# A change to a kernel

A Trainium2 kernel in Tile. Each change is traced through the code before it is run; then its result is given, and at the end why.

## The inputs

From the reference program:

~~~python
D_MODEL = 1024
BATCH = 1
SEQ = 256
DEPTH = 2
MIX_WIDTH = D_MODEL
GDN_HEADS = 4
GDN_HEAD_DIM = 128
GDN_WIDTH = GDN_HEADS * GDN_HEAD_DIM
GDN_CONV = 4
GDN_CHUNK = 64
NSA_HEADS = 8
NSA_KV_HEADS = 2
NSA_HEAD_DIM = 64
NSA_WIDTH = NSA_HEADS * NSA_HEAD_DIM
NSA_KV_WIDTH = NSA_KV_HEADS * NSA_HEAD_DIM
CMP_LEN = 32
CMP_STRIDE = 16
CMP_HIDDEN = 2 * NSA_HEAD_DIM
SEL_BLOCK = 64
N_SELECT = 16
WINDOW = 512
Q_BLOCK = 128
ROPE_THETA = 500000.0
ROT_DIM = NSA_HEAD_DIM // 4
D_FF = 2816
N_ADA = 9
NORM_EPS = 1e-6
IN_SIZES = (3 * GDN_WIDTH, GDN_WIDTH, GDN_HEADS, GDN_HEADS,
            NSA_WIDTH, NSA_KV_WIDTH, NSA_KV_WIDTH, NSA_KV_WIDTH,
            NSA_KV_WIDTH, NSA_KV_WIDTH, NSA_KV_WIDTH, 3 * NSA_HEADS)
IN_WIDTH = sum(IN_SIZES)
N_MIXERS = 2
N_META = 16
BLOCK = 128
EPS = 1e-6
NEG_INF = -1e30
FOX_HEADS = 16
FOX_HEAD_DIM = D_MODEL // FOX_HEADS
FOX_IN = 3 * D_MODEL + FOX_HEADS
FOX_FORGET_BIAS = 2.0
HG_HEADS = 8
HG_KEY_DIM = 128
N_GROUPS = 4
TOP_K = 2
def setup_inputs(seed=0):
    out = dict(first_inputs(seed))
    for name, value in second_inputs(seed + 1).items():
        if name != "x":
            out[name + "_2"] = value
    return out
def setup_inputs(seed=0):
    import zlib
    import numpy as np
    out = dict(_drawn_inputs(seed))
    spreads = {}
    factors = {'norm_g': 2.789,
     'gdn_norm_g': 5.031,
     'cmp_pe_k': 4.696,
     'nsa_norm_g': 4.081,
     'fox_norm_2': 3.613,
     'fox_b_f_2': 2.75,
     'fox_q_norm_2': 4.021,
     'fox_k_norm_2': 7.068,
     'hg_norm_2': 3.996,
     'hg_b_f_2': 64.0,
     'hg_lb_logits_2': 2.976,
     'hg_o_norm_2': 14.468,
     'moe_b_grp_2': 23.765,
     'moe_b_rt_2': 16.221,
     'moe_norm_2': 6.003}
    for name, (base, spread) in spreads.items():
        noise = np.random.default_rng([zlib.crc32(name.encode()), seed]).standard_normal(out[name].shape)
        drawn = base * np.exp(spread * noise) if base else spread * noise
        out[name] = jnp.asarray(drawn.astype(out[name].dtype))
    for name, factor in factors.items():
        out[name] = (out[name] * factor).astype(out[name].dtype)
    return out
~~~

## The kernel

This version passes the check below. Parts that the changes do not touch are left out, as marked.

~~~python
import math
from contextlib import ExitStack
import numpy as np
import concourse.bass as bass
from concourse import mybir
F32 = mybir.dt.float32
F32R = mybir.dt.float32r
BF16 = mybir.dt.bfloat16
I32 = mybir.dt.int32
AF = mybir.ActivationFunctionType
OP = mybir.AluOpType
AX = mybir.AxisListType
PSUM = bass.MemoryType.PSUM
P = 128
T1 = 256
T2 = 272
D = 1024
KD = 8
EPS = 1e-6
LN_EXP = "natural_log_exp_and_others"
class Ring:
    def __init__(self, *pools):
        self.slots, self.at = [p for p, n in pools for _ in range(n)], 0
    def next(self):
        p = self.slots[self.at]
        self.at = (self.at + 1) % len(self.slots)
        return p
class Kernel:
    def __init__(self, tc, I, ctx):
        self.tc, self.nc, self.I, self.ctx = tc, tc.nc, I, ctx
        ep = ctx.enter_context
        self.cp = ep(tc.tile_pool(name="const", bufs=1))
        self.hp = ep(tc.tile_pool(name="h", bufs=1))
        self.tp = ep(tc.tile_pool(name="t", bufs=2))
        self.pp = ep(tc.tile_pool(name="ps", bufs=2, space=PSUM))
        self.ahead, self.parts, self.soon, self.sums = [], [], None, {}
        self.uid = 0
    def name(self, s):
        self.uid += 1
        return f"{s}_{self.uid}"
    def tile(self, pool, shape, dt=F32, tag=None, bufs=None):
        kw = {} if bufs is None else {"bufs": bufs}
        return pool.tile(list(shape), dt, name=self.name(tag), tag=tag, **kw)
    def bank(self, tag, bufs=2):
        return self.tile(self.pp, [P, 512], F32, tag=tag, bufs=bufs)
    def pool(self, st, name, n, **kw):
        return st.enter_context(self.tc.tile_pool(name=self.name(name), bufs=n, reuse_waits="tile", **kw))
    def buffers(self, st, raws, ws=0):
        self.raw1 = self.pool(st, "raw", raws), raws
        self.raws = Ring(self.raw1)
        if ws:
            self.split_buffers(st, ws)
    def split_buffers(self, st, ws):
        self.w1 = (self.pool(st, "wh", ws), self.pool(st, "wl", ws)), ws
        self.ws = Ring(self.w1)
    def more(self, st, raws, ws=0):
        new = lambda n, b: self.pool(st, n, b, side="right")
        if raws:
            self.raws = Ring((new("rawx", raws), raws), self.raw1)
        if ws:
            self.ws = Ring(((new("whx", ws), new("wlx", ws)), ws), self.w1)
        st.callback(self.less)
    def less(self):
        self.raws, self.ws = Ring(self.raw1), Ring(self.w1)
    def tables(self, s):
        return self.tc.keep_in_program_order(self.nc.scalar.preload_act_table_set(s)).ins
    def load(self, src, cols):
        return self.ahead.pop(0) if self.ahead else self.fetch(src, cols)
    def fetch(self, src, cols):
        t = self.tile(self.raws.next(), [P, 2048], tag="raw")
        self.fetched = self.nc.sync.dma_start(t[:, :cols], src).ins
        return t[:, :cols]
    def load_ahead(self, srcs):
        self.ahead = [self.load(s, c) for s, c in srcs]
    def consts(self, pool):
        nc, I = self.nc, self.I
        self.cols = [self.tile(p, I[f"cols{b}"].shape, tag="cols") for b, p in enumerate((pool, self.cp))]
        self.cstt = {b: self.tile(p, I[f"cst{b}"].shape, tag=f"cst{b}") for b, p in ((0, pool), (4, self.cp), (1, pool))}
        nc.scalar.dma_start(self.cols[0], I["cols0"])
        self.ones = self.tile(self.cp, [P, P], tag="ones")
        nc.vector.memset(self.ones, 1.0)
        self.eps = self.tile(self.cp, [P, 1], tag="eps")
        nc.vector.memset(self.eps, EPS)
        self.onec = self.ones[:, 0:1]
        self.eps2 = self.tile(self.cp, [P, 1], tag="eps2")
        nc.vector.memset(self.eps2, EPS * EPS)
        self.qsc = self.tile(self.cp, [P, 1], tag="qsc")
        nc.vector.memset(self.qsc, -0.5 * math.log(P))
    def more_consts(self, pool):
        nc, I = self.nc, self.I
        nc.sync.dma_start(self.cols[1], I["cols1"])
        for b in self.cstt:
            nc.sync.dma_start(self.cstt[b], I[f"cst{b}"])
        self.masks(pool, "caus")
        self.sutri = self.tile(self.cp, [P, P], BF16, tag="sutrib")
        self.onesb = self.tile(self.cp, [P, P], BF16, tag="onesb")
        nc.vector.tensor_copy(self.sutri, self.cst("sutri"))
        nc.vector.memset(self.onesb, 1.0)
    def masks(self, pool, key):
        nc = self.nc
        self.identb = self.tile(pool, [P, P], BF16, tag="identb")
        self.caus = self.tile(pool, [P, P], BF16, tag="causb")
        nc.vector.tensor_copy(self.identb, self.cst("ident"))
        nc.vector.tensor_copy(self.caus, self.cst(key))
    def col(self, key, n=1):
        return self.lcol(key, 0, n)
    def split_w(self, raw, n, engine=None):
        nc = self.nc
        if self.parts:
            return self.parts.pop(0)
        return self.new_parts(raw, n, engine)
    def new_parts(self, raw, n, engine=None):
        nc = self.nc
        wh, wl = (self.tile(p, [P, 1024], F32R, tag="w") for p in self.ws.next())
        nc.scalar.activation(wh[:, :n], raw, AF.Copy)
        (engine or nc.vector).tensor_sub(wl[:, :n], raw, wh[:, :n])
        return wh, wl
    def split_ahead(self, srcs, n=None):
        ws = [self.load(s, c) for s, c in srcs]
        todo = [w[:, a:a + 1024] for w in ws for a in range(0, w.shape[1], 1024)]
        self.ahead, self.parts = ws + self.ahead, [self.split_w(w, 1024) for w in todo[:n]]
    def mm3(self, ps, raw, nk, h, T, k0=0, first=True, last=True, engine=None):
        self.products(ps, self.split_w(raw, nk * P, engine), 0, nk, h, T, k0, first, last)
    def products(self, ps, w, w0, nk, h, T, k0=0, first=True, last=True):
        nc = self.nc
        (wh, wl), (hh, hl) = w, h
        for k in range(nk):
            a, b = (t[:, (w0 + k) * P:(w0 + k + 1) * P] for t in (wh, wl))
            nc.tensor.matmul(ps[:, :T], a, hh[:, k0 + k, :T], start=first and k == 0, stop=False)
            nc.tensor.matmul(ps[:, :T], a, hl[:, k0 + k, :T], start=False, stop=False)
            nc.tensor.matmul(ps[:, :T], b, hh[:, k0 + k, :T], start=False, stop=last and k == nk - 1)
    def ss_begin(self):
        self.ss = self.bank("e", 1)
    def ss_add(self, xk, k, T):
        nc = self.nc
        sq = self.tile(self.tp, [P, T2], tag="sq")
        nc.scalar.activation(sq[:, :T], xk, AF.Square)
        nc.tensor.matmul(self.ss[:, :T], self.ones, sq[:, :T], start=k == 0, stop=k == KD - 1)
    def ss_slow(self, xk, k, T, scale=1.0, key="ss"):
        nc, sums = self.nc, self.sums
        if k == 0:
            sums[key] = self.tile(self.tp, [P, T2], tag="rstd")[:, :T]
        sq = self.tile(self.tp, [P, T2], tag="sq")[:, :T] if k else sums[key]
        nc.scalar.activation(sq, xk, AF.Square, scale=scale)
        if 0 < k < KD - 1:
            nc.gpsimd.tensor_add(sums[key], sums[key], sq)
        if k >= KD - 2:
            nc.tensor.matmul(getattr(self, key)[:, :T], self.ones, sums[key] if k < KD - 1 else sq,
                             start=k < KD - 1, stop=k == KD - 1)
    def rstd(self, T, n=D):
        nc = self.nc
        r = self.tile(self.tp, [P, T2], tag="rstd")
        nc.scalar.activation(r[:, :T], self.ss[:, :T], AF.Ln, bias=self.eps, scale=1.0 / n)
        self.scaled = nc.scalar.activation(r[:, :T], r[:, :T], AF.Exp, scale=-0.5).ins
        return r
    def norm_split(self, x, r, gs, shift, T):
        nc = self.nc
        hh = self.tile(self.hp, [P, KD, T2], F32R, tag="hh")
        hl = self.tile(self.hp, [P, KD, T2], F32R, tag="hl")
        for k in range(KD):
            t = self.tile(self.tp, [P, T2 + 16], tag="nrm")
            nc.vector.scalar_tensor_tensor(t[:, :T], x[:, k, :T], gs[:, k:k + 1], r[:, :T], op0=OP.mult, op1=OP.mult)
            if shift is None:
                nc.scalar.activation(hh[:, k, :T], t[:, :T], AF.Copy)
                last = nc.vector.tensor_sub(hl[:, k, :T], t[:, :T], hh[:, k, :T])
            else:
                self.shifted = nc.scalar.activation(hh[:, k, :T], t[:, :T], AF.Identity, bias=shift[:, k:k + 1]).ins
                last = nc.vector.scalar_tensor_tensor(hl[:, k, :T], t[:, :T], shift[:, k:k + 1], hh[:, k, :T],
                                                      op0=OP.add, op1=OP.subtract)
        self.normed = last.ins
        return hh, hl
    def ada_begin(self, pool):
        nc = self.nc
        self.cs = self.tile(pool, [P, D], tag="cs")
        nc.sync.dma_start(self.cs, self.I["c"].partition_broadcast(P))
        nc.scalar.activation(self.cs, self.cs, AF.Silu)
        self.mod = [self.tile(pool, [P, 72], tag=f"mod{l}") for l in range(2)]
    def ada(self, l, t):
        nc = self.nc
        w = self.fetch(self.I["ada_w"][l, t], 2048)
        m = self.mod[l][:, 2 * t:2 * t + 2]
        for i in range(2):
            wi = w[:, i * D:(i + 1) * D]
            nc.vector.tensor_tensor_reduce(wi, wi, self.cs, scale=1.0, scalar=0.0, op0=OP.mult, op1=OP.add,
                                           accum_out=m[:, i:i + 1])
        nc.vector.tensor_add(m, m, self.lcol("ada_b", l, 72)[:, 2 * t:2 * t + 2])
    def fill_plan(self, items, steps):
        self.fill_items, self.fill_n, self.fill_steps, self.fill_at = list(items), len(items), steps, 0
    def fill(self):
        self.fill_at += 1
        while self.fill_items and (self.fill_n - len(self.fill_items)) * self.fill_steps < self.fill_at * self.fill_n:
            with self.tc.issue_after(self.normed):
                self.ada(*self.fill_items.pop(0))
    def fill_rest(self):
        while self.fill_items:
            self.ada(*self.fill_items.pop(0))
    def mod_vec(self, l, i):
        nc = self.nc
        m = self.mod[l]
        gs = self.tile(self.tp1, [P, KD], tag="gs")
        o, g = (3 * i + 1) * 8, self.lcol("norm_g", 3 * l + i, 8)
        for a in range(0, KD, 2):
            nc.vector.scalar_tensor_tensor(gs[:, a:a + 2], m[:, o + a:o + a + 2], 1.0, g[:, a:a + 2],
                                           op0=OP.add, op1=OP.mult)
        return gs, m[:, 3 * i * 8:(3 * i + 1) * 8], m[:, (3 * i + 2) * 8:(3 * i + 3) * 8]
    def ffn(self, l, i, h, x, gate, final=None):
        nc, I = self.nc, self.I
        T = T1
        with ExitStack() as st:
            fp = st.enter_context(self.tc.tile_pool(name=self.name("ffn"), bufs=1, reuse_waits="tile"))
            ah = self.tile(fp, [P, 22, T], F32R, tag="ah")
            al = self.tile(fp, [P, 22, T], F32R, tag="al")
            lead = []
            for f in range(22):
                if (l, i, f) == (0, 0, 0):
                    lead = [(self.bank("ab"[a % 2]), w) for a, w in enumerate(self.lead)]
                    for k in range(KD):
                        for ps, w in lead:
                            self.products(ps, w, k, 1, h, T, k, k == 0, k == KD - 1)
                if lead:
                    g, u = (lead.pop(0)[0] for _ in range(2))
                else:
                    w = self.load(I["ffn_w_in"][l, i, f], 2048)
                    if self.soon and f == 4:
                        with self.tc.issue_after(self.fetched):
                            self.soon()
                        self.soon = None
                    g, u = self.bank("a"), self.bank("b")
                    with ExitStack() as sw:
                        if (l, i) == (0, 0):
                            sw.enter_context(self.tc.issue_after(self.normed))
                            sw.enter_context(self.tc.issue_after(self.shifted))
                        self.mm3(g, w[:, 0:1024], KD, h, T)
                        self.mm3(u, w[:, 1024:2048], KD, h, T)
                s = self.tile(self.tp1, [P, T], tag="silu")
                nc.scalar.activation(s, g[:, :T], AF.Silu)
                nc.vector.tensor_mul(s, s, u[:, :T])
                nc.scalar.activation(ah[:, f, :], s, AF.Copy)
                nc.vector.tensor_sub(al[:, f, :], s, ah[:, f, :])
                self.fill()
            self.tables(LN_EXP)
            hg = self.tile(self.tp1, [P, KD], tag="hg")
            nc.vector.tensor_scalar_mul(hg, gate, 0.5)
            self.ss_begin()
            if final is not None:
                self.ss2 = self.bank("c")
            for m in range(KD):
                ps = self.bank("a")
                for hf in range(2):
                    w = self.load(I["ffn_w_out"][l, i, m, hf], 1408)
                    for k0, nk in ((0, 6), (6, 5)):
                        self.mm3(ps, w[:, k0 * P:(k0 + nk) * P], nk, (ah, al), T, hf * 11 + k0,
                                 hf + k0 == 0, hf == 1 and k0 == 6)
                nc.vector.scalar_tensor_tensor(x[:, m, :T], ps[:, :T], hg[:, m:m + 1], x[:, m, :T], op0=OP.mult, op1=OP.add)
                self.ss_slow(x[:, m, :T], m, T)
                if final is not None:
                    g = final[:, m:m + 1]
                    self.ss_slow(x[:, m, :T], m, T, g, "ss2")
                    nc.vector.tensor_scalar_mul(x[:, m, :T], x[:, m, :T], g)
                self.fill()
    def rope_tables(self, pool):
        nc = self.nc
        cosF = self.tile(pool, [P, T1], tag="cosF")
        sinF = self.tile(pool, [P, T1], tag="sinF")
        with self.tc.tile_pool(name="rope", bufs=1) as rp:
            pi = self.tile(rp, [P, T1], I32, tag="pi")
            nc.sync.dma_start(pi, self.I["pos"].partition_broadcast(P))
            ang = self.tile(rp, [P, T1], tag="ang")
            nc.vector.tensor_copy(ang, pi)
            nc.vector.tensor_scalar_mul(ang, ang, self.col("invf"))
            for dst, turn in ((sinF, 0.0), (cosF, 0.25)):
                n = self.tile(rp, [P, T1], tag="turns")
                r = self.tile(rp, [P, T1], tag="angr")
# ... lines 274 to 284 left out
    def cst(self, key, n=P):
        b, o = CST[key]
        return self.cstt[b][:, o:o + n]
    def block_consts(self, b, pool):
        t = self.tile(pool, self.I[f"cst{b}"].shape, tag=f"cst{b}")
        self.tc.keep_in_program_order(self.nc.scalar.dma_start(t, self.I[f"cst{b}"]))
        self.cstt[b] = t
    def mm(self, out, lhsT, rhs, start=True, stop=True):
        return self.nc.tensor.matmul(out, lhsT, rhs, start=start, stop=stop)
    def lcol(self, key, l, n):
        b, o = COLS[key]
        return self.cols[b][:, o + l * n:o + (l + 1) * n]
    def mix(self, l, h, x, gate, cosF, sinF):
        nc, I, mm, tile, bank = self.nc, self.I, self.mm, self.tile, self.bank
        T = T1
        TT, STT, TS, ACT = (nc.vector.tensor_tensor, nc.vector.scalar_tensor_tensor,
                            nc.vector.tensor_scalar, nc.scalar.activation)
        ident, ones = self.cst("ident"), self.ones
        with ExitStack() as st:
# ... lines 304 to 314 left out
            def project(i):
                key = order[i]
                if i % 2 == 0:
                    n = min(2, len(order) - i) * 1024
                    proj["w"] = self.load(I["mix_w_in"][l, i // 2][:, :n], n)
                w = proj["w"][:, (i % 2) * 1024:(i % 2) * 1024 + 1024]
                ps = bank("a")
                self.mm3(ps, w, KD, h, T)
                return ps
# ... lines 324 to 349 left out
            def late(*a, **kw):
                with self.tc.issue_after(pin):
                    ACT(*a, **kw)
            sg = tile(mp, [P, 2, 32], tag="sg")
# ... lines 354 to 357 left out
            def gdn():
# ... lines 359 to 383 left out
                for a in range(4):
# ... lines 385 to 390 left out
                    late(r, ss, AF.Ln, bias=self.eps)
                    ACT(r, r, AF.Exp, scale=-0.5, bias=self.qsc if a < 2 else 0.0)
                    v = qkv[:, 2 * a:2 * a + 2, :].rearrange("p a b -> p (a b)")
                    nc.vector.tensor_mul(v, v, r)
# ... lines 395 to 399 left out
                for p in range(2):
# ... lines 401 to 403 left out
                    R = bank("b")
# ... lines 405 to 414 left out
                for p in range(2):
# ... lines 416 to 419 left out
                    R = bank("b")
# ... lines 421 to 423 left out
                    L = bank("c")
                    for hd in range(4):
                        mm(L[:, hd * P:(hd + 1) * P], qkv[:, 4 + hd, cs], kb[:, hd, :])
                    LT = tile(gp, [P, 4, P], tag="LT", bufs=2)
# ... lines 428 to 439 left out
                def scores(p):
                    cs = slice(p * P, (p + 1) * P)
                    at = bank("b")
                    for hd in range(4):
                        mm(at[:, hd * P:(hd + 1) * P], qkv[:, 4 + hd, cs], qkv[:, hd, cs])
                    attn[p] = decT[:, 4 * p:4 * p + 4, :]
                    TT(attn[p], v4(at), attn[p], op=OP.mult)
                    TT(qkv[:, 0:4, cs], qkv[:, 0:4, cs], eg[:, 4 * p:4 * p + 4, :], op=OP.mult)
                def by_token(p):
                    cs = slice(p * P, (p + 1) * P)
                    kps, vps = bank("b"), bank("c")
                    for hd in range(4):
                        nc.tensor.transpose(kps[:, hd * P:(hd + 1) * P], qkv[:, 4 + hd, cs], ident)
                        nc.tensor.transpose(vps[:, hd * P:(hd + 1) * P], qkv[:, 8 + hd, cs], ident)
                    kbg, kg, vb = (tile(self.lp, [P, 4, P], tag=s, bufs=2) for s in ("kbg", "kg", "vb"))
                    bc = lambda c: c.unsqueeze(2).to_broadcast([P, 4, P])
                    TT(kbg, v4(kps), bc(kbs[:, 4 * p:4 * p + 4]), op=OP.mult)
                    TT(kg, v4(kps), bc(kgs[:, 4 * p:4 * p + 4]), op=OP.mult)
                    TT(vb, v4(vps), bc(sg[:, p, 0:4]), op=OP.mult)
                    tok[p] = (kbg, kg, vb)
                along = {1: lambda: scores(0), 2: lambda: scores(1), 3: lambda: by_token(0), 4: lambda: by_token(1)}
                for lv in range(1, 6):
                    for p in range(2):
                        CT = tile(gp, [P, 4, P], tag="CT", bufs=2)
# ... lines 464 to 467 left out
                        X = tile(gp, [P, 4, P], tag="X", bufs=2)
# ... lines 469 to 482 left out
                S = tile(self.lp, [P, 4, P], tag="S")
# ... lines 484 to 493 left out
                for ch in range(4):
# ... lines 495 to 509 left out
                    if ch < 3:
# ... lines 511 to 513 left out
                        if ch == 0:
                            nc.vector.tensor_copy(f4(S), sp)
                        else:
                            for hd in range(4):
                                e = eg[:, 4 * p + hd, o + 63:o + 64]
                                STT(S[:, hd, :], S[:, hd, :], e, sp[:, hd * P:(hd + 1) * P], op0=OP.mult, op1=OP.add)
            steps, left = gdn(), [GDN_MAX]
            def beside(n):
                for _ in range(n):
                    if left[0]:
                        left[0] -= 1
                        next(steps)
            attention = self.nsa(l, nm, jp, project, nsa, sg, cosF, sinF, beside)
            js.close()
# ... lines 528 to 543 left out
            done = 0
            for n, _ in enumerate(steps):
                if n in ATT:
                    attend(done)
# ... lines 548 to 564 left out
            def out(c, hf):
                w = self.load(I["mix_w_out"][l, c, hf], 2048)
                for a in range(2):
                    parts = self.split_w(w[:, a * 1024:(a + 1) * 1024], 1024)
                    for b in range(2):
                        self.products(acc[2 * a + b], parts, 4 * b, 4, (yh, yl), T, 4 * hf, hf == 0, hf == 1)
                        if hf:
                            m = 4 * c + 2 * a + b
                            STT(x[:, m, :T], acc[2 * a + b][:, :T], gate[:, m:m + 1], x[:, m, :T], op0=OP.mult, op1=OP.add)
                            self.ss_slow(x[:, m, :T], m, T)
# ... lines 575 to 583 left out
    def nsa(self, l, mp, jp, project, nsa, sg, cosF, sinF, beside):
        nc, I, mm, tile, bank = self.nc, self.I, self.mm, self.tile, self.bank
        T = T1
        TT, STT, ACT = nc.vector.tensor_tensor, nc.vector.scalar_tensor_tensor, nc.scalar.activation
        ident = self.cst("ident")
        KC, VC, KS, VS, KW, VW = range(6)
        def rope(c):
            ps = bank("d", 1)
            mm(ps[:, :T], self.cst("rot"), nsa[:, c, :])
            t = tile(jp, [P, T], tag="rt", bufs=2)
            TT(t, ps[:, :T], sinF, op=OP.mult)
            TT(nsa[:, c, :], nsa[:, c, :], cosF, op=OP.mult)
            TT(nsa[:, c, :], nsa[:, c, :], t, op=OP.add)
        def inputs(c):
            ps = project(17 + c)
            ACT(nsa[:, c, :], ps[:, :T], AF.Copy, scale=0.125 if c >= 6 else 1.0)
            if c not in (VC, VS, VW):
                rope(c)
            beside(STEPS[0])
# ... lines 603 to 605 left out
        for s, c in enumerate((KC, VC)):
# ... lines 607 to 611 left out
            A = tile(jp, [P, 16, 30], tag="cmpA")
# ... lines 613 to 631 left out
        KB = tile(jp, [P, 30], tag="KB")
# ... lines 633 to 637 left out
        E = tile(jp, [P, 4, 32], tag="cmpE")
# ... lines 639 to 644 left out
        VB = tile(mp, [P, 8, 64], tag="VB")
# ... lines 646 to 656 left out
        PC = tile(jp, [P, 2, 4, 32], tag="PC")
# ... lines 658 to 685 left out
        PT = tile(mp, [P, T], tag="PTc")
# ... lines 687 to 730 left out
    def fox(self, norm, x, xs):
        nc, I, mm, tile, bank = self.nc, self.I, self.mm, self.tile, self.bank
        T = T2
        TT, STT, ACT = nc.vector.tensor_tensor, nc.vector.scalar_tensor_tensor, nc.scalar.activation
        ident, ones = self.cst("ident"), self.ones
        BL = [(0, 16), (16, P), (16 + P, P)]
        with ExitStack() as st:
            self.split_buffers(st, 4)
            op = self.pool(st, "foxo", 1)
# ... lines 740 to 772 left out
            def project(j):
                qk = []
                for i, nm in enumerate("qkv"):
# ... lines 776 to 781 left out
                    if i < 2:
# ... lines 783 to 788 left out
                        ACT(r[:, :T], r[:, :T], AF.Exp, scale=-0.5)
                        STT(t, ps[:, :T], gq if i == 0 else self.col("fox_k"), r[:, :T], op0=OP.mult, op1=OP.mult)
                        qk.append(t)
                    else:
                        ACT(t, ps[:, :T], AF.Copy)
                        vp = bank("e", 1)
# ... lines 795 to 844 left out
    def out_proj(self, l, w_dram, h, x):
        nc, T = self.nc, T2
        self.ss_begin()
        self.lgp = self.bank("d", 1)
        for m in range(KD):
            if m % 2 == 0:
                w = self.load(w_dram[m // 2], 2048)
            ps = self.bank("a")
            self.mm3(ps, w[:, (m % 2) * 1024:(m % 2) * 1024 + 1024], KD, h, T)
            nc.vector.tensor_add(x[:, m, :], ps[:, :T], x[:, m, :])
            self.route_add(l, m, x)
    def decay_bounds(self, pool):
        nc, ACT, TT = self.nc, self.nc.scalar.activation, self.nc.vector.tensor_tensor
        lb, l1, nbf = (self.tile(self.rp, [P, 8], tag=t) for t in ("lb", "l1", "nbf"))
        e0, e1, s = (self.tile(pool, [P, 8], tag=t) for t in ("lbe0", "lbe1", "lbs"))
# ... lines 860 to 874 left out
    def before_experts(self, xs):
        self.rawx = self.pool(xs, "rawx", RAWX, side="right"), RAWX
    def hgrn(self, x, xs):
        nc, I, mm, tile, bank = self.nc, self.I, self.mm, self.tile, self.bank
        T = T2
        TT, STT, TS, ACT = (nc.vector.tensor_tensor, nc.vector.scalar_tensor_tensor,
# ... lines 881 to 883 left out
        with ExitStack() as st:
# ... lines 885 to 892 left out
            r = self.rstd(T)
            with self.tc.issue_after(self.scaled):
                self.split_ahead([(I["hg_w_in"][0], 2048)], 1)
            h = self.norm_split(x, r, self.col("hg_n", KD), None, T)
            def project(u):
                if u % 2 == 0:
                    cur["w"] = self.load(I["hg_w_in"][u // 2], 2048)
                ps = bank("a")
                self.mm3(ps, cur["w"][:, (u % 2) * 1024:(u % 2) * 1024 + 1024], KD, h, T,
                         engine=nc.gpsimd if u % 8 == HG_POOL else None)
                return ps
            lb, l1, nbf = self.decays
            bf = self.col("hg_bf", 8)
            BL = [(0, C0), (C0, P), (C0 + P, P)]
# ... lines 907 to 909 left out
            def silu(out, ps):
                t = tile(gp, [P, T], tag="hs", bufs=2)
                ACT(t, ps, AF.Exp, scale=-1.0)
                ACT(t, t, AF.Ln, bias=self.onec)
                ACT(t, t, AF.Exp, scale=-1.0)
                TT(out, ps, t, op=OP.mult)
# ... lines 916 to 994 left out
            def heads(pr, f, k, b, q, sg, vts):
# ... lines 996 to 1000 left out
                for lv, hb in enumerate((64, 32, 16, 8, 4, 2, 1, 0)):
                    n = 64 if hb else P
                    s4 = bank("b")[:, 0:4 * n].rearrange("p (a b) -> p a b", a=4)
                    t0 = C0
                    if hb:
                        t0 = 0 if hb < C0 else C0
                        W = tile(gp, [P, 2, T], tag="hW", bufs=2)[:, :, t0:]
                        level(W, hb, slice(t0, T), f, k, b, q)
                        if t0 == 0:
                            nc.gpsimd.tensor_copy(W0[:, :, lv - 2, :], W[:, :, 0:C0])
                    for i in range(2):
                        for c in range(2):
                            o = s4[:, 2 * i + c, :]
                            cs = slice(C0 - t0 + c * P, C0 - t0 + (c + 1) * P)
                            if hb:
                                mm(o.rearrange("p (n c) -> p n c", c=hb), W[:, i, cs],
                                   W[:, i, cs].rearrange("p (n w c) -> p n w c", w=2, c=hb)[:, :, 1, :])
                            else:
                                mm(o, k[:, i, C0 + c * P:C0 + (c + 1) * P], q[:, i, C0 + c * P:C0 + (c + 1) * P])
                    if hb >= 16:
                        for r in range(0, P, 2 * hb):
                            ACT(pm[r:r + hb, :, r + hb:r + 2 * hb], s4[r:r + hb, :, r // 2:r // 2 + hb], AF.Copy)
                    elif hb:
                        half = lambda a: a.rearrange("p a (n w c) -> p a n w c", w=2, c=hb)[:, :, :, 1, :]
                        full = lambda a: a.rearrange("p a (n c) -> p a n c", c=hb)
                        nc.vector.copy_predicated(half(pm), full(msk(lv, 64)), full(s4))
                    else:
                        nc.vector.copy_predicated(pm, msk(lv, P), s4)
                for i in range(2):
# ... lines 1030 to 1055 left out
                    nc.vector.tensor_sub(ol[:, hd, :], r, oh[:, hd, :])
            with self.tc.issue_after(self.scaled):
                nxt = inputs(0)
            for pr in range(4):
# ... lines 1060 to 1066 left out
    def routers(self, pool):
        nc = self.nc
        self.wr = self.tile(pool, [P, 2, KD, 36], tag="wr")
        self.tc.keep_in_program_order(nc.scalar.dma_start(self.wr, self.I["moe_w_rt"]))
    def router_gains(self):
        nc = self.nc
        for l in range(2):
            for k in range(KD):
                nc.vector.tensor_scalar_mul(self.wr[:, l, k, :], self.wr[:, l, k, :], self.lcol("moe_n", l, KD)[:, k:k + 1])
    def route_add(self, l, m, x):
        nc, T = self.nc, T2
        xm = x[:, m, :]
        if m == 0:
            big = [self.tile(self.hp, [P, KD, T2], F32R, tag=t).rearrange("p a b -> p (a b)") for t in ("hh", "hl")]
# ... lines 1081 to 1083 left out
        y = self.tile(self.tp, [P, T2 + 16], tag="nrm")
# ... lines 1085 to 1087 left out
        if m % 4 == 0:
            self.tk = self.tk + [self.bank(t) for t in "cbb"] if m else [self.bank(t) for t in "bbc"]
        tk, c = self.tk[m // 4 * 3:], slice((m % 4) * P, (m % 4 + 1) * P)
        for a in range(2):
# ... lines 1092 to 1094 left out
        if m == 3:
            self.xg = self.tile(self.rp, [P, KD, 4, 64], tag="xg")
# ... lines 1097 to 1099 left out
    def route(self, l, mp):
        nc, I, mm, tile, bank = self.nc, self.I, self.mm, self.tile, self.bank
        T = T2
        TT, STT, TS, ACT = (nc.vector.tensor_tensor, nc.vector.scalar_tensor_tensor,
# ... lines 1104 to 1108 left out
        R = {}
# ... lines 1110 to 1128 left out
        def top(v, n, key, tag, oh=None, same=OP.is_equal):
            m, c = t3(1, tag + "m")[:, :, 0], t3(1, tag + "c")[:, :, 0]
            oh = t3(n, tag + "o") if oh is None else oh
            nc.vector.tensor_reduce(m, v, axis=AX.X, op=OP.max)
            TT(oh, v, bc(m, n), op=OP.is_equal)
            TT(oh, oh, row(key, n), op=OP.mult)
            nc.vector.tensor_reduce(c, oh, axis=AX.X, op=OP.max)
            TT(oh, oh, bc(c, n), op=same)
            return m, oh
# ... lines 1138 to 1145 left out
        def rows(b):
            for a in range(3):
                hi, lo = (t[a][b] if a == 2 else t[a][:, b * 512:(b + 1) * 512] for t in xt)
                src = self.tk[3 * b + 2][:, 0:P] if a == 2 else self.tk[3 * b + a] if b else self.half[:, a, :]
                y = t3(P, "ry", r=1)[:, 0, :] if a == 2 else spare[:, a, :]
                ACT(y, src, AF.Copy, scale=rcol[:, a:a + 1])
                ACT(hi, y, AF.Copy)
                nc.gpsimd.tensor_sub(lo, y, hi)
# ... lines 1154 to 1158 left out
        E = tile(mp, [P, 6, 32], tag="rE")
# ... lines 1160 to 1165 left out
        for i in range(3):
            for i2 in range(i + 1):
                n = TB[i2][1]
                before = sutri8.rearrange("p a b -> p (a b)") if i2 == 2 else self.sutri if i2 == i else self.onesb
                mm(rk[:, i * 32:i * 32 + 32], before[:n], mb[:n, i2, :], i2 == 0, i2 == i)
        for i, (s0, n) in enumerate(TB):
# ... lines 1172 to 1251 left out
    def moe(self, l, x, ahead, done):
        with ExitStack() as st:
            pool = lambda n, b=1: self.tc.tile_pool(name=self.name(n), bufs=b, reuse_waits="tile")
            self.mp = st.enter_context(pool("moe"))
            with ExitStack() as xs:
                self.raws = Ring(self.rawx, self.raw1, (self.pool(xs, "rawy", RAWY, side="right"), RAWY))
                xs.callback(self.less)
                with pool("route") as rp:
                    R, pt, last, rest = self.route(l, rp)
                    up = self.up_products(l, R)
                    gs, end = up(0, pt=pt)
                    with self.tc.issue_after(end.ins), self.tc.issue_after(self.gathered):
                        rest()
                with pool("exp") as ep:
                    self.experts(l, x, R, up, gs, ep, ahead, done)
    def select(self, R, b):
        nc, i256 = self.nc, self.cst("i256", 256)
        pt = self.tile(self.mp, [P, 3, 256], F32R, tag="pt")
        for a in range(3):
            nc.vector.tensor_scalar(pt[:, a, :], i256, R["kb"][:, a, b:b + 1], None, op0=OP.is_equal)
            last = nc.vector.scalar_tensor_tensor(pt[:, a, :], i256, R["kb"][:, 3 + a, b:b + 1], pt[:, a, :],
                                                  op0=OP.is_equal, op1=OP.add)
        return pt, last
    def pair(self):
        return self.bank("d", 1), self.bank("e", 1)
    def by_token(self, ps, k, sel):
        for i in range(2):
            for a in range(2):
                self.mm(ps, self.xt[i][a][:, k * P:(k + 1) * P], sel[:, a, :], i + a == 0, False)
        r = slice(k % 4 * 32, k % 4 * 32 + 16)
        for i in range(2):
            self.mm(ps, self.xt[i][2][k // 4][r], sel[r, 2, :], False, i == 1)
    def up_products(self, l, R):
# ... lines 1285 to 1287 left out
        def gather(b, pt, k):
            ps = bank("de"[k % 2], 1)
            self.by_token(ps[:, 0:256], k, pt)
            t = self.xg[:, k]
            out = t.rearrange("p e s -> p (e s)")
            if k % 2:
                self.gathered = nc.vector.tensor_copy(out, ps[:, 0:256]).ins
            else:
                ACT(out, ps[:, 0:256], AF.Copy)
            xg[b, k] = t
# ... lines 1298 to 1318 left out
    def experts(self, l, x, R, up, gs, mp, ahead, done):
        nc, I, mm, tile, bank = self.nc, self.I, self.mm, self.tile, self.bank
        T = T2
        TT, STT, TS, ACT = (nc.vector.tensor_tensor, nc.vector.scalar_tensor_tensor,
# ... lines 1323 to 1325 left out
        def down(e, aT):
            Y = bank("b")
# ... lines 1328 to 1343 left out
        def combine(ys, m, ps=None):
            ps = ps or self.pair()
            n = 2 * len(ys)
            for j, (y, q) in enumerate((y[p], y[2]) for y in ys for p in range(2)):
                for i in range(2):
                    r = slice(64 * i, 64 * i + 64)
                    mm(ps[i][:, :T], y[r, m * P:(m + 1) * P], q[r], j == 0, j == n - 1)
            for i in range(2):
                TT(x[:, m + 4 * i, :], ps[i][:, :T], x[:, m + 4 * i, :], op=OP.add)
        groups = [2] * 15 + [1, 1]
        ys, prev = [], self.act(gs)
        for e in range(1, 32):
            gs, _ = up(e, todo)
            ys.append(down(e - 1, prev))
            prev = self.act(gs)
            if len(ys) == groups[0]:
                todo = [lambda m=m, ys=ys: combine(ys, m) for m in range(4)]
                ys = []
                groups.pop(0)
        for t in todo:
            t()
        with self.tc.issue_after(self.acted):
            self.tables(LN_EXP)
        ys = [down(31, prev)]
        self.raws = Ring(self.raw1)
        self.load_ahead(ahead)
        for m, t in enumerate(("aa", "cc", "db", "eb")):
            combine(ys, m, [bank(s, 1 if s in "de" else 2) for s in t])
        self.ss = bank("a")
        done()
        n = RAW - len(ahead)
        self.raws = Ring((self.rawx[0], 8 - n), (self.raw1[0], n))
        self.overflow(l, x, R, done)
    def act(self, gs):
        nc, mp = self.nc, self.mp
        ps = self.bank("c")
        for f in range(4):
            nc.tensor.transpose(ps[:, f * P:(f + 1) * P], gs[:, f * P:(f + 1) * P], self.cst("ident"))
        pv = ps.rearrange("p (f s) -> p f s", f=4)
        a = self.tile(mp, [P, 4, 64], tag="aT")
        self.acted = nc.scalar.activation(a, pv[:, :, 0:64], AF.Silu).ins
        nc.vector.tensor_mul(a, a, pv[:, :, 64:128])
        return a
    def overflow(self, l, x, R, done):
        nc, I, mm, tile, bank, mp = self.nc, self.I, self.mm, self.tile, self.bank, self.mp
        T = T2
        TT, TS = nc.vector.tensor_tensor, nc.vector.tensor_scalar
# ... lines 1391 to 1393 left out
        with self.tc.For_i(0, cnt, 1) as j:
# ... lines 1395 to 1416 left out
            G, Y = bank("a"), bank("b")
# ... lines 1418 to 1436 left out
            for m in range(4):
                ps = self.pair()
                for i in range(2):
                    r = slice(64 * i, 64 * i + 64)
                    mm(ps[i][:, :T], y[r, m * P:(m + 1) * P], q[r])
                for i in range(2):
                    TT(x[:, m + 4 * i, :], ps[i][:, :T], x[:, m + 4 * i, :], op=OP.add)
            nc.vector.tensor_scalar_add(R["ok"], R["ok"], -64.0)
            done()
            self.tables(LN_EXP)
COLS = {}
CST = {}
RAW = 6
AHEAD = 2
HG_AHEAD = 3
RAWX = 7
RAWY = 5
MIX_RAW = 1
MIX_W = 1
LEAD = (1, 2)
FILL_LAG = 10
STEPS = (1, 2)
GDN_MAX = 9
ATT = (4, 10)
HG_POOL = 7
WARM = 30
YB = 2
TB = [(0, P), (P, P), (2 * P, 16)]
MAGIC = 12582912.0
TWO_PI = (6.28125, 0.0019350051879882812, 3.019916050561733e-07)
NEG = -1e30
def constants():
    t = np.arange(P)
    same = (t[:, None] // 64) == (t[None, :] // 64)
    le = t[:, None] <= t[None, :]
    parts = {b: [] for b in range(6)}
    n = {b: 0 for b in range(6)}
    def add(key, a, b=2):
        CST[key] = (b, n[b])
        n[b] += a.shape[1]
        parts[b].append(a.astype(np.float32))
# ... lines 1478 to 1513 left out
    add("H16", h16.reshape(P, 80), 3)
    rowc = lambda v: np.broadcast_to(np.asarray(v, np.float64)[None, :], (P, len(v)))
    add("desc4", rowc(4 - np.arange(4)))
    add("desc32", rowc(32 - np.arange(32)))
# ... lines 1518 to 1521 left out
    add("sid", 64 * np.arange(32)[None, :] + (t % 64)[:, None] + 1)
    return {f"cst{b}": np.ascontiguousarray(np.concatenate(p, 1)) for b, p in parts.items()}
def layout(inputs):
    A = {}
    f = lambda a: np.ascontiguousarray(np.asarray(a))
    colv = ([], [])
    def col(key, a, b=1):
        COLS[key] = b, sum(c.shape[1] for c in colv[b])
        colv[b].append(np.asarray(a))
# ... lines 1531 to 1548 left out
    cat = lambda fn: np.concatenate([fn(l) for l in L2], 1)
    g = {k: np.asarray(v) for k, v in inputs.items()}
    col("conv", cat(lambda l: g["gdn_conv_w"][l].reshape(4, 12, P).transpose(2, 1, 0).reshape(P, 48)), 0)
    rows = lambda v: np.broadcast_to(v[None, :], (P, v.shape[0]))
# ... lines 1553 to 1555 left out
    col("nsa_g", cat(lambda l: np.tile(g["nsa_norm_g"][l], 2)[:, None]), 0)
# ... lines 1557 to 1573 left out
    for i, ix in enumerate(idx):
        src = g["mix_w_in"][:, :, small if ix is None else ix].reshape(2, KD, P, -1).transpose(0, 2, 1, 3)
        wi[:, i, :, :, :src.shape[-1]] = src
    A["mix_w_in"] = f(wi.reshape(2, 14, 2, P, 1024).transpose(0, 1, 3, 2, 4).reshape(2, 14, P, 2048))
# ... lines 1578 to 1584 left out
    col("fox_q", np.tile(g["fox_q_norm_2"][0], 2)[:, None])
    col("fox_k", np.tile(g["fox_k_norm_2"][0], 2)[:, None])
# ... lines 1587 to 1614 left out
def program(tc, I, out):
    with ExitStack() as ctx:
        K = Kernel(tc, I, ctx)
        nc = tc.nc
        xp = ctx.enter_context(tc.tile_pool(name="x", bufs=1))
        x = K.tile(xp, [P, KD, T2], tag="x")
        x1 = x[:, :, 16:]
        some = lambda l, a, b: [(l, t) for t in range(a, b)]
        xp2 = ctx.enter_context(tc.tile_pool(name="c2", bufs=1))
        with ExitStack() as ctx1:
            rp = ctx1.enter_context(tc.tile_pool(name="rope_t", bufs=1))
            K.tp1 = ctx1.enter_context(tc.tile_pool(name="t1", bufs=2))
            plan = {(0, 0): some(0, 8, 32), (0, 2): some(0, 32, 36) + some(1, 0, 12),
                    (1, 0): some(1, 12, 32), (1, 2): some(1, 32, 36)}
            K.buffers(ctx1, 3, 2)
            for subs in ([(0, 0)], [(0, 1)], [(0, 2), (1, 0)], [(1, 1)], [(1, 2)]):
                with ExitStack() as st:
# ... lines 1632 to 1637 left out
                        K.consts(rp)
                        cosF, sinF = K.rope_tables(rp)
                        K.tables(LN_EXP)
                        K.ss_begin()
                        for k in range(KD):
                            K.ss_add(x1[:, k, :], k, T1)
                        lead = K.lead = []
                        for t in range(4):
                            K.ada(0, 4 + t)
                            K.ada(0, t)
                            if t in LEAD:
                                w = K.fetch(I["ffn_w_in"][0, 0, LEAD.index(t)], 2048)
                                lead += [K.new_parts(w[:, a:a + 1024], 1024, nc.gpsimd) for a in (0, 1024)]
                    for l, i in subs:
                        if mixer:
                            K.split_ahead([(I["mix_w_in"][l, 0], 2048)])
                        elif (l, i) != (0, 0):
                            K.split_ahead([(I["ffn_w_in"][l, i // 2, f], 2048) for f in range(AHEAD)])
                        gs, shift, gate = K.mod_vec(l, i)
                        h = K.norm_split(x1, K.rstd(T1), gs, shift, T1)
                        K.fill_plan(plan.get((l, i), []), 28)
                        if (l, i) == (0, 0):
                            K.tables("silu_and_others")
                            K.fill_at, K.fill_steps = -FILL_LAG, 28 - FILL_LAG
                            K.soon = lambda: (K.more_consts(rp), nc.sync.dma_start(x[:, :, 0:16], I["meta"]))
                        if mixer:
                            K.mix(l, h, x1, gate, cosF, sinF)
                        else:
                            K.ffn(l, i // 2, h, x1, gate, K.col("final", KD) if (l, i) == (1, 2) else None)
                        K.fill_rest()
                        if (l, i) == (0, 2):
                            with tc.issue_after(K.normed):
                                K.router_gains()
                    if subs[0] == (1, 1):
                        rm = K.tile(xp2, [P, 16], tag="rm")
                        sq = K.tile(K.tp, [P, T2], tag="sq")[:, 0:P]
                        nc.scalar.activation(sq.rearrange("p (k t) -> p k t", k=KD), x[:, :, 0:16], AF.Square)
                        ss = K.bank("c")
                        for k in range(KD):
                            K.mm(ss[:, 0:16], K.ones, sq[:, 16 * k:16 * k + 16], k == 0, k == KD - 1)
                        nc.scalar.activation(rm, ss[:, 0:16], AF.Ln, bias=K.eps, scale=1.0 / D)
                        nc.scalar.activation(rm, rm, AF.Exp, scale=-0.5)
                    if subs[0] == (0, 0):
                        K.block_consts(2, xp2)
                        K.routers(xp2)
        K.buffers(ctx, RAW)
        K.rp = ctx.enter_context(tc.tile_pool(name="rows", bufs=1))
        r1 = K.rstd(T1)
        r = K.tile(K.tp, [P, T2], tag="rstd")
        nc.vector.tensor_copy(r[:, 0:16], rm)
        rt = r[:, 16:]
        u = K.tile(K.tp, [P, T2], tag="sq")[:, :T1]
# ... lines 1690 to 1693 left out
        def first():
            h = K.norm_split(x, r, K.col("fox_n", KD), None, T2)
            for k in range(KD):
                nc.vector.tensor_mul(x1[:, k, :], x1[:, k, :], r1[:, :T1])
            return h
        def squares():
            for i in range(KD):
                k = i // 2 + i % 2 * 4
                K.ss_add(x[:, k, :], k, T2)
        def store():
            for m in range(4):
                nc.sync.dma_start(out[:, m::4, :], x[:, m::4, 16:])
        with ExitStack() as xs:
            K.fox(first, x, xs)
            K.moe(0, x, [(I["hg_w_in"][u], 2048) for u in range(HG_AHEAD)], squares)
        with ExitStack() as xs:
            K.hgrn(x, xs)
            K.moe(1, x, [], store)
def kernel(**inputs):
# ... lines 1713 to 1715 left out
    A = layout(inputs)
    nc = bacc.Bacc("TRN2", target_bir_lowering=False, num_devices=1)
    I = {k: nc.dram_tensor(f"in_{k}", v.shape, mybir.dt.from_np(v.dtype), kind="ExternalInput").ap() for k, v in A.items()}
    out = nc.dram_tensor("out_0", (P, KD, T1), F32, kind="ExternalOutput").ap()
    with tile.TileContext(nc, schedule_with_timeline_sim=True) as tc:
        program(tc, I, out)
    r = run_bass_kernel_spmd(nc, [{f"in_{k}": v for k, v in A.items()}], core_ids=[0])
    y = r.results[0]["out_0"]
    return np.ascontiguousarray(y.transpose(2, 1, 0).reshape(1, T1, D))
~~~

## The check

Each version is built for the chip and then run in the instruction-level simulator with its race detector on. The run must end, and the outputs must be finite and agree with the reference within bounds. A version can fail by a data race, a semaphore race, a deadlock, NaN or inf, wrong values, a read of memory that it has not written, or a refusal by the build. The simulator fills memory that was never written with NaN and refuses most reads of bytes that still belong to an earlier tile. Tile gives a tile its slot at its first write; tiles of one tag take their slots in the order in which the code first writes them, while other ready work may be reordered; a deadlock over slots is found when the kernel is built.

## Change 1, to the kernel above

~~~diff
--- before.py
+++ after.py
@@ -184,8 +184,8 @@
             nc.vector.tensor_tensor_reduce(wi, wi, self.cs, scale=1.0, scalar=0.0, op0=OP.mult, op1=OP.add,
                                            accum_out=m[:, i:i + 1])
         nc.vector.tensor_add(m, m, self.lcol("ada_b", l, 72)[:, 2 * t:2 * t + 2])
-    def fill_plan(self, items, steps):
-        self.fill_items, self.fill_n, self.fill_steps, self.fill_at = list(items), len(items), steps, 0
+    def fill_plan(self, items, steps, lag=0):
+        self.fill_items, self.fill_n, self.fill_steps, self.fill_at = list(items), len(items), steps, -lag
     def fill(self):
         self.fill_at += 1
         while self.fill_items and (self.fill_n - len(self.fill_items)) * self.fill_steps < self.fill_at * self.fill_n:
@@ -234,7 +234,7 @@
                         self.mm3(u, w[:, 1024:2048], KD, h, T)
                 s = self.tile(self.tp1, [P, T], tag="silu")
                 nc.scalar.activation(s, g[:, :T], AF.Silu)
-                nc.vector.tensor_mul(s, s, u[:, :T])
+                self.mid = nc.vector.tensor_mul(s, s, u[:, :T]).ins
                 nc.scalar.activation(ah[:, f, :], s, AF.Copy)
                 nc.vector.tensor_sub(al[:, f, :], s, ah[:, f, :])
                 self.fill()
@@ -1454,7 +1454,9 @@
 MIX_RAW = 1
 MIX_W = 1
 LEAD = (1, 2)
-FILL_LAG = 10
+FILL_LAG = {(0, 0): 10, (0, 2): 0, (1, 0): 0, (1, 2): 0, (0, 1): 0, (1, 1): 0}
+FILL_TO = {(0, 0): 28, (0, 2): 28, (1, 0): 28, (1, 2): 20, (0, 1): 1, (1, 1): 1}
+X = 0
 STEPS = (1, 2)
 GDN_MAX = 9
 ATT = (4, 10)
@@ -1655,18 +1657,17 @@
                             K.split_ahead([(I["ffn_w_in"][l, i // 2, f], 2048) for f in range(AHEAD)])
                         gs, shift, gate = K.mod_vec(l, i)
                         h = K.norm_split(x1, K.rstd(T1), gs, shift, T1)
-                        K.fill_plan(plan.get((l, i), []), 28)
+                        K.fill_plan(plan.get((l, i), []), FILL_TO[l, i] - FILL_LAG[l, i], FILL_LAG[l, i])
                         if (l, i) == (0, 0):
                             K.tables("silu_and_others")
-                            K.fill_at, K.fill_steps = -FILL_LAG, 28 - FILL_LAG
                             K.soon = lambda: (K.more_consts(rp), nc.sync.dma_start(x[:, :, 0:16], I["meta"]))
                         if mixer:
                             K.mix(l, h, x1, gate, cosF, sinF)
                         else:
                             K.ffn(l, i // 2, h, x1, gate, K.col("final", KD) if (l, i) == (1, 2) else None)
                         K.fill_rest()
-                        if (l, i) == (0, 2):
-                            with tc.issue_after(K.normed):
+                        if (l, i) == (1, 2):
+                            with tc.issue_after(K.mid):
                                 K.router_gains()
                     if subs[0] == (1, 1):
                         rm = K.tile(xp2, [P, 16], tag="rm")
~~~

### Trace

1. The diff, hunk by hunk.
- Hunk 1: `fill_plan` gains `lag=0` and sets `fill_at = -lag`. Python state only: `fill_items`, `fill_n`, `fill_steps`, `fill_at`.
- Hunk 2: the `tensor_mul(s, s, u[:, :T])` in `ffn` is recorded as `self.mid`. Same instruction, tile tag "silu", PSUM tag "b".
- Hunk 3: `FILL_LAG` becomes a dict; `FILL_TO` and `X = 0` are new globals.
- Hunk 4: `fill_plan` gets `FILL_TO - FILL_LAG` and `FILL_LAG`; the override for (0, 0) goes; `router_gains()` moves from sub (0, 2) after `K.normed` to sub (1, 2) after `K.mid`. It touches `self.wr` (tag "wr", pool `xp2`, [128, 2, 8, 36]) and the "moe_n" columns.

2. Keys and values. The loop visits (0,0), (0,1), (0,2), (1,0), (1,1), (1,2); both dicts hold all six keys. Old against new as (steps, start):
- (0,0): old (18, -10); new 28-10 = 18, start -10. Identical.
- (0,2), (1,0): old (28, 0); new (28, 0). Identical.
- (0,1), (1,1): `plan.get` gives `[]`; `while self.fill_items and ...` stops at the empty list, and steps is only multiplied, never a divisor. No instruction arises.
- (1,2): old (28, 0); new (20, 0). This is the only altered fill.
Between the new `fill_plan` and the removed override stood only `K.tables`, with no `fill()`, so setting the values earlier changes nothing. The removed line carried no wait.

3. Fill in (1,2). Items are `some(1, 32, 36)`, n = 4. An item issues while done × steps < at × 4, with at = f + 1.
- Old, steps 28: t=32 at at=1; t=33 at 28 < 32, at=8; t=34 at 56 < 60, at=15; t=35 at 84 < 88, at=22, that is f=21.
- New, steps 20: t=32 at at=1 (f=0); t=33 at 20 < 24, at=6 (f=5); t=34 at 40 < 44, at=11 (f=10); t=35 at 60 < 64, at=16 (f=15).
These write `self.mod[1][:, 64:72]`. `mod_vec(1, 2)` returns as gate `m[:, 64:72]`. Is the gate read before it is written? The read is `tensor_scalar_mul(hg, gate, 0.5)` after the 22 trips; the last write is traced at f=15, before it. Each item is popped once, so `tensor_add(m, m, ada_b)` runs once per pair of columns. The sources `self.cs`, `ada_w` and `cols` are all written in sub (0,0). Shift and scale, columns 48:64 (t=24..31), come from the unchanged plan of (1,0).

4. Slots of tag "raw". `ada` calls `self.fetch`, which takes `self.raws.next()`. Can the earlier fetches close a cycle over slots? With `AHEAD = 2`, f=0 and f=1 pop prefetched tiles, which `split_ahead` has already split before the norm. From f=2 on, `load` fetches w, and both `mm3` calls split it (`activation(wh...)`, `tensor_sub(wl...)`) before `self.fill()` ends the trip. At f=5, 10 and 15 every earlier raw tile therefore has all its readers traced before the new fetch, so its slot wait points only at earlier instructions. The ada tile's own readers, the two `tensor_tensor_reduce`, need only the fetch, `cs` and the edge to `self.normed`, all earlier. The number of fetches in the sub is the same as before, 2 + 20 + 4 + 16, so the ring ends at the same position. The size of the extra ring is set in lines of `program` that are left out; the argument holds for any size.

5. `self.mid`. `ffn` runs in (1,2) just before the use, so `K.mid` is the multiply of f=21 in that call, a Vector instruction. `.ins` is taken from a Vector builder's result as in `self.normed = last.ins`. `router_gains` traces 16 `nc.vector.tensor_scalar_mul`, on the same engine, each given an ordering edge to `mid`. Could that edge close a cycle? `mid` depends on Silu and the matmuls into `u`; none reads `wr`. The edges run from later-traced to earlier-traced instructions only.

6. Who writes the operands of `router_gains` first? `self.wr` is loaded by `nc.scalar.dma_start(self.wr, self.I["moe_w_rt"])` in `K.routers(xp2)` at the end of sub (0,0); Tile places the wait on that DMA, since the multiply reads the tile. `xp2` is entered on `ctx` and outlives `ctx1`. The scalar `lcol("moe_n", l, KD)[:, k:k + 1]` lies in `cols[0]` (pool `rp`, alive until `ctx1` closes) or `cols[1]` (pool `cp`, loaded by `more_consts` at f=4 of the first ffn); the `col` call for it is left out, and both tiles are written and alive at (1,2). Operands are fp32 SBUF, [128, 36] slices with a [128, 1] scalar, all starting at partition 0: unchanged and legal on Vector.

7. Is the scaling done once, and before the first use? `(l, i) == (1, 2)` is true on one trip only, the last, and `router_gains` loops over both l, so each slice `wr[:, l, k, :]` is scaled once. The readers belong to routing: `route_add` is called from `out_proj`, and `route` from `moe`, reached through `K.fox(first, x, xs)` and `K.moe(0, ...)`, traced after `ctx1` closes. The lines that read `wr` are left out. No printed line of `ffn` or `mix` reads it, and no routing call is made inside the loop over subs, so the printed readers' callers all follow the scaling in trace order and get a read-after-write wait.

8. Neighbours on Vector. After `mid` come `tensor_sub(al[:, 21, :], ...)`, `hg`, and the splits for `ffn_w_out`. The 16 multiplies may fall among them. They touch disjoint slices of `wr`, and none reads another's output. The Trainium skill, VectorE: DVE Perf Modes, describes a hang that needs an instruction with two SBUF tensor inputs starting in different quadrants; these have one tensor and a scalar, both from partition 0, and the neighbours in `ffn` start at partition 0 too. No PSUM bank is touched, so accumulation groups "a", "e" and "c" are unaffected. The ada instructions at f=5, 10, 15 work in place on their raw tile and on `mod`.

9. The global `X = 0`. The printed `X = tile(gp, [P, 4, P], tag="X", bufs=2)` is a local of `gdn` and shadows it; `AX.X` is an attribute. Does it overwrite an earlier global? The printed module lines define none by that name. No tile or pool is added, so no space sum is needed.

10. Weighing. Values are unchanged; only the trace positions of three ada items and of 16 multiplies move. No fault was found. The riskiest new access is the in-place scaling of `self.wr`, now late: it is closed by `if (l, i) == (1, 2)` lying inside `ctx1`, ahead of `K.fox` and `K.moe`. Next is the gate read, closed by t=35 issuing at f=15. A residual possibility is a scheduling deadlock from lines left out. The version should pass.

Verdict before the run: it passes the check (chance of passing: 92 in 100).

### Result

The version passed the check.

## Why change 1 passed

A near version read memory that it had not written, or went out of bounds:

~~~text
RuntimeError: Attempt to read data for sbuf tensor mod1_10_103 (id: 9) accessed memory that's partially uninitialized
~~~

From that version to this one:

~~~diff
--- before.py
+++ after.py
@@ -1455,5 +1455,6 @@
 MIX_W = 1
 LEAD = (1, 2)
-FILL_LAG = {(0, 0): 12, (0, 2): 0, (1, 0): 0, (1, 2): 0}
+FILL_LAG = {(0, 0): 10, (0, 2): 0, (1, 0): 0, (1, 2): 0, (0, 1): 0, (1, 1): 0}
+FILL_TO = {(0, 0): 28, (0, 2): 28, (1, 0): 28, (1, 2): 20, (0, 1): 1, (1, 1): 1}
 X = 0
 STEPS = (1, 2)
@@ -1657,5 +1658,5 @@
                         gs, shift, gate = K.mod_vec(l, i)
                         h = K.norm_split(x1, K.rstd(T1), gs, shift, T1)
-                        K.fill_plan(plan.get((l, i), []), 30 - FILL_LAG[l, i] if (l, i) in plan else 30, FILL_LAG.get((l, i), 0))
+                        K.fill_plan(plan.get((l, i), []), FILL_TO[l, i] - FILL_LAG[l, i], FILL_LAG[l, i])
                         if (l, i) == (0, 0):
                             K.tables("silu_and_others")
~~~

The fragile place is the fill schedule in sub (1, 2): items t=32..35 write `self.mod[1][:, 64:72]`, the gate, and `tensor_scalar_mul(hg, gate, 0.5)` reads it right after the 22 trips of the f loop. The rule comes from the code: `fill()` runs once a trip, and an item is traced only when done × steps < at × n, so every item that writes the gate must issue by at = 22. An item traced after the read gives the read nothing to wait on.

`FILL_TO` keeps this right: 20 for (1, 2) issues t=35 at 60 < 64, at=16. The earlier kernel's 28 was just enough: 84 < 88, at=22.

The near version passed `30 - FILL_LAG[l, i]`, 30 steps for (1, 2). t=35 needs 90 < 4 × at, so at=23, reached only in the `ffn_w_out` loop, after `hg`. Columns 70:72 were unwritten at the read, which fits "mod1_10_103 ... partially uninitialized"; the message names the tile, not the instruction, but of the printed reads of `self.mod[1]` only the one into `hg` in (1, 2) is traced ahead of its writer. Sub (1, 0) would fit too, but there the last gate item, t=11 of (0, 2)'s plan, issues at 450 < 464, at=29 of 30, in time.

On a chip. No chip run of this version is shown, and a pass in the simulator leaves that open.

The trace in hindsight. Step 3 decided it: it counted the issue points in (1, 2) (at = 1, 6, 11, 16) and set the last against the read by `hg`; these recount correctly. One detail of step 3 is false: it lists `ada_w` among the sources written in sub (0, 0), but `ada_w` is an input in DRAM that the kernel only reads; the conclusion does not depend on it. 

Step 3 tested the gate for (1, 2) only; the other subs were closed by step 2 as unchanged. Steps 4, 6 and 7 rested partly on left-out lines: the extra ring's size, the `col` call for "moe_n", and the readers of `wr`. The build settles the doubt of step 10 about a scheduling deadlock, and the run settles, for the simulator, that `wr` is scaled before its use.

To carry over. When a change alters the pace at which deferred producers are spread over a loop, compute the trip at which the last producer of each value is traced and compare it with the trace position of that value's first read.
